# A change to a kernel

A Trainium2 kernel in raw Bass. Each change is traced through the code before it is run; then its result is given, and at the end why.

## The inputs

From the reference program:

~~~python
D_MODEL = 2048
BATCH = 1
SEQ = 256
DEPTH = 1
CHUNK = 64
MIX_WIDTH = D_MODEL
POOL_WIDTH = MIX_WIDTH // 2
POOL_WINDOWS = (2, 4, 8, 16)
POOL_GROUP = POOL_WIDTH // len(POOL_WINDOWS)
HGRN_WIDTH = MIX_WIDTH - POOL_WIDTH
HGRN_HEAD_DIM = 128
HGRN_HEADS = HGRN_WIDTH // HGRN_HEAD_DIM
IN_WIDTH = POOL_WIDTH + 4 * HGRN_WIDTH
D_FF = 4 * D_MODEL
EPS = 1e-6
GRID_W = 64
CTX_LEN = 256
N_MIXERS = 3
N_MOD = 6
NEG_INF = -1e30
D_FF_2 = 5632
FFN_CONV = 3
CHUNK_2 = 128
A_WIDTH = 2 * D_MODEL
A_GROUPS = 16
NA_HEADS = 16
NA_HEAD_DIM = D_MODEL // NA_HEADS
NA_KH_MAX = 8
NA_KW = 16
RNN_WIDTH = D_MODEL
RNN_HEADS = 16
RNN_HEAD_DIM = RNN_WIDTH // RNN_HEADS
RNN_CONV = 4
RG_C = 8.0
N_A_LAYERS = (DEPTH + N_MIXERS - 1) // N_MIXERS
N_B_LAYERS = (DEPTH + N_MIXERS - 2) // N_MIXERS
N_C_LAYERS = (DEPTH + N_MIXERS - 3) // N_MIXERS
_drawn_inputs = setup_inputs
def setup_inputs(seed=0):
    out = dict(first_inputs(seed))
    for name, value in second_inputs(seed + 1).items():
        if name != "x":
            out[name + "_2"] = value
    return out
def setup_inputs(seed=0):
    import zlib
    import numpy as np
    out = dict(_drawn_inputs(seed))
    spreads = {}
    factors = {'pool_b': 4.947,
     'ada_b_2': 2.673,
     'ffn_conv_b_2': 7.666,
     'a_g_v_2': 3.61,
     'a_b_s_2': 2.764}
    for name, (base, spread) in spreads.items():
        noise = np.random.default_rng([zlib.crc32(name.encode()), seed]).standard_normal(out[name].shape)
        drawn = base * np.exp(spread * noise) if base else spread * noise
        out[name] = jnp.asarray(drawn.astype(out[name].dtype))
    for name, factor in factors.items():
        out[name] = (out[name] * factor).astype(out[name].dtype)
    return out
~~~

## The kernel

This version passes the check below. Parts that the changes do not touch are left out, as marked.

~~~python
import concourse.bass as bass
from concourse import mybir
from contextlib import ExitStack
F32 = mybir.dt.float32
F32R = mybir.dt.float32r
I32 = mybir.dt.int32
ACT = mybir.ActivationFunctionType
ALU = mybir.AluOpType
AX = mybir.AxisListType
P = 128
T = 256
D = 2048
KT = D // P
NC = 512
MT = NC // P
UK = 2
UW = UK * NC
RING = 4
# ... lines 19 to 34 left out
G_MLP = 14
G_AV = G_MLP + 32
G_AU = G_AV + 8
G_FF = G_AU + 16
# ... lines 39 to 45 left out
ADA_PER_VEC = 32
H_A, H_F = 16, 24
S_X, S_MIX, S_X1, S_MLP, S_X2, S_ATT, S_END = range(7)
# ... lines 49 to 64 left out
def build(nc, xt, wstream, astream, adab, gains, rows, gvrow, cwp, bsp, wsT, poolw, poolp, lbl, masks, corr,
          eye_in, out):
    ctx = ExitStack()
    with ctx:
        ctx.enter_context(nc.sbuf_tensor("slab", [P, SPAN // 4], F32))
# ... lines 70 to 76 left out
        def place(name, offset, shape, dt=F32):
            return nc.alloc_sbuf_tensor_at(name, shape, dt, offset=offset)
        sem = lambda n: ctx.enter_context(nc.semaphore(n))
        KB = 1024
# ... lines 81 to 83 left out
        xs = place("xs", region(32 * KB), [P, KT, 2 * T], F32R)
        o_hs = region(32 * KB)
        hs = place("hs", o_hs, [P, KT, 2 * T], F32R)
# ... lines 87 to 90 left out
        o_vs = region(4 * KB)
        o_t = region(10 * KB)
        xn = place("xn", o_t, [P, 3, 2, T])
        rsw = place("rsw", o_t, [P, 2, P])
# ... lines 95 to 100 stand in the diff
        acc = place("acc", o_out, [P, 2, D])
        ws = place("ws", o_out, [P, 16, P])
        gate2 = place("gate2", o_out + 8 * KB, [P, D])
        vtok = place("vtok", o_v, [P, 2, AV])
# ... lines 105 to 107 left out
        zt = place("zt", o_v + 16 * KB, [P, MT, T])
        gt = place("gt", o_v + 20 * KB, [P, MT, T])
        zs = place("zs", o_v + 24 * KB, [P, 2, MT, T])
# ... lines 111 to 145 left out
        ones = place("ones", region(512), [P, P])
# ... lines 147 to 154 left out
        rs = place("rs", region(64), [P, 7, 2])
# ... lines 156 to 163 left out
        bank = [ctx.enter_context(nc.psum_tensor(f"bank{i}", [P, NC], F32)) for i in range(4)]
        mis = [ctx.enter_context(nc.psum_tensor(f"mis{i}", [P, NC], F32)) for i in range(4)]
# ... lines 166 to 181 left out
        bank_free = sem("bank_free")
        tok_ready = sem("tok_ready")
        tr_done = sem("tr_done")
        hid_hi = sem("hid_hi")
        hid_lo = sem("hid_lo")
# ... lines 187 to 197 left out
        y_ready = sem("y_ready")
# ... lines 199 to 201 left out
        ss_ready = sem("ss_ready")
        var_ready = sem("var_ready")
        sd_ready = sem("sd_ready")
        rs_ready = sem("rs_ready")
# ... lines 206 to 211 stand in the diff
        xs_hi = sem("xs_hi")
        xs_lo = sem("xs_lo")
        tile_t = sem("tile_t")
        tile_hi = sem("tile_hi")
# ... lines 216 to 256 left out
        def span_at(l):
            return 4 * T - 2 * (4 * T // LEVELS[l])
        def halves(ap, m):
            return ap.rearrange("p (n s m) -> p n s m", s=2, m=m)
# ... lines 261 to 267 stand in the diff
            if j == G_DT:
                return first_unit(j) + 10
            return G_OUT * GU + 12 if j == G_OUT else first_unit(j) + units_of(j)
        block = ctx.enter_context(nc.Block())
        @block.sync
        def _(sp):
# ... lines 274 to 283 left out
            def row(r, dst):
                sp.dma_start(dst[:, :], rows[r:r + 1, :].to_broadcast([P, D])).then_inc(row_arrived[r], 16)
            def spatial_part(g):
                sp.dma_start(ws[:, 2 * g:2 * g + 2, :], wsT[:, 2 * g:2 * g + 2, :]).then_inc(ws_arrived, 16)
            def gv_part(g):
                sp.dma_start(gvb[:, :], gvrow[0:1, g * NC:(g + 1) * NC].to_broadcast([P, NC])).then_inc(gv_arrived, 16)
# ... lines 290 to 347 left out
        def _(pe):
# ... lines 349 to 392 left out
            def token_half(src, kt0, n, last, o, b):
                slot = n % RING
                h = slice(b * P, (b + 1) * P)
                l = slice(T + b * P, T + (b + 1) * P)
                for k in range(UK):
                    c = slice(k * NC, (k + 1) * NC)
# ... lines 399 to 406 left out
            def group(j, src, token=True, wait=None, between=None, by_halves=False, second=None):
                n, units = first_unit(j), units_of(j)
                if j >= 2:
                    pe.wait_ge(bank_free, 2 * j if j == G_FF else 2 * j - 2)
                for u in range(units):
                    if wait:
                        pe.wait_ge(*wait(u))
                    if by_halves and u == units - 1:
                        last_unit(src, UK * u, n + u, [sum_bank(j, b)[:, :] for b in range(2)])
# ... lines 416 to 422 stand in the diff
                    if between:
                        between(u)
            def to_features(z, i):
# ... lines 426 to 431 left out
                elif i >= 4:
                    pe.wait_ge(tm_ready, 7 * (z - 2) + i - 4) if i > 4 else pe.wait_ge(tile_t, 2 * (z - 2) + 2)
                for k in range(2):
                    for b in range(2):
                        o = mis[i % 4][:, k * T + b * P:k * T + (b + 1) * P]
# ... lines 437 to 442 left out
            def normed(z):
                def wait(u):
                    if z < 2:
                        return xs_lo, 8 * z + u + 1
                    return (xs_lo, 16 + 7 * (z - 2) + u) if u else (tile_lo, 2 * (z - 2) + 1)
                return wait
            def entering(z):
                def between(u):
                    if u + 3 < 8:
                        to_features(z, u + 3)
                return between
# ... lines 454 to 461 stand in the diff
                                          t1[:, b, m * P:(m + 1) * P], eye[:, :])
                    if m % 2:
                        mm.then_inc(tr_done, 1)
            def level(hf, it):
                m, b = LEVELS[it - 1], mis[it % 2]
# ... lines 467 to 473 left out
                else:
                    pe.wait_ge(h_both, hf * (len(LEVELS) - 1) + it)
                    for h in range(4):
                        k = slice(h * P, (h + 1) * P)
# ... lines 478 to 480 left out
            def diagonal(hf):
# ... lines 482 to 484 left out
                for s in range(8):
                    h, tt = s // 2, s % 2
                    mm = pe.matmul(mis[2 + tt][:, h * P:(h + 1) * P], kk[:, h * T + tt * P:h * T + (tt + 1) * P],
                                   qq[:, 4 * hf + h, tt * P:(tt + 1) * P], start=True, stop=True)
                mm.then_inc(h_sc, 1)
            def turn():
                pe.wait_ge(h_evac, 2 * ITEMS)
                pe.wait_ge(bank_free, 12)
# ... lines 493 to 495 left out
            def weigh():
                pe.wait_ge(h_turned, 2)
                for hh in range(HEADS):
                    hf, h = hh // 4, hh % 4
                    c = slice(h * P, (h + 1) * P)
                    v = [vv[:, s, hh * P:(hh + 1) * P] for s in range(2)]
                    pe.matmul(mis[hf][:, c], sc[:, hf, 0, h, :], v[0], start=True, stop=True)
                    pe.matmul(mis[2 + hf][:, c], sc[:, hf, 2, h, :], v[0], start=True, stop=False)
                    mm = pe.matmul(mis[2 + hf][:, c], sc[:, hf, 1, h, :], v[1], start=False, stop=True)
                mm.then_inc(h_o, 1)
            def pool():
# ... lines 507 to 509 left out
                for e in range(POOLT):
                    for k in range(2):
                        mm = pe.matmul(mis[e // 2][:, (e % 2) * T:(e % 2 + 1) * T],
# ... lines 513 to 515 left out
            def heads_to_features(hf):
                pe.wait_ge(h_y, hf + 1)
                pe.wait_ge(mix_t, 4)
                for hh in range(4 * hf, 4 * hf + 4):
                    for b in range(2):
                        mm = pe.transpose(mis[hh // 2][:, (hh % 2) * T + b * P:(hh % 2) * T + (b + 1) * P],
                                          oo[:, b, hh * P:(hh + 1) * P], eye[:, :])
                    if hh % 2:
                        mm.then_inc(h_tr, 1)
# ... lines 525 to 532 stand in the diff
            pe.wait_ge(cst, 1)
            busy(12, ones)
            pe.wait_ge(first_arrived, 32)
            enter(0)
            work = {}
            for hf, j0 in ((0, 2), (1, 4)):
                for it in range(ITEMS):
                    work[(j0 + (it + ITEM_AT) // GU, (it + ITEM_AT) % GU)] = (hf, it)
            for j in range(G_OUT):
                def between(u, j=j):
# ... lines 543 to 549 stand in the diff
                    if (j, u) == (6, 1):
                        turn()
                    if (j, u) == (6, 3):
                        weigh()
                    if (j, u) == (8, 5):
                        pool()
                    if (j, u) == (9, 6):
                        heads_to_features(0)
                group(j, xs, token=j in (4, 5, 8, 9), wait=normed(0), between=between)
            for i in range(2 * GU):
                g, u = i // (GU // 2) % 2, i % (GU // 2) + i // GU * (GU // 2)
                if u == 0:
                    pe.wait_ge(bank_free, 2 * (G_OUT + g) - 2)
                pe.wait_ge(mix_lo, u + 1)
                token_unit(hs, UK * u, G_OUT * GU + i, u == 0, u == GU - 1, bank[2 * g:2 * g + 2])
                if i == 5:
                    heads_to_features(1)
            for g in (2, 3):
                group(G_OUT + g, hs, by_halves=g == 3)
            pe.wait_ge(mix_lo, 8)
            busy(14, eye)
# ... lines 571 to 592 stand in the diff
                def between(u, g=g):
                    if g == 0:
                        entering(2)(u)
                group(G_AV + g, xs, wait=normed(2), between=between, second=None if g else (tile_lo, 2))
# ... lines 597 to 603 stand in the diff
                                       start=True, stop=True)
                mm.then_inc(mixs_ready, 1)
            for half in range(2):
                for p in range(4):
                    g = 4 * half + p
# ... lines 609 to 615 stand in the diff
                            spatial(g)
                    group(G_AU + 8 * half + p, xs, wait=normed(2), between=between)
                for g in range(4):
# ... lines 619 to 625 stand in the diff
            enter(3)
            for c in range(3):
                ups = 8 if c < 2 else 6
                for p in range(ups):
                    group(G_FF + 12 * c + p, xs, token=False, wait=normed(3),
                          between=entering(3) if c == 0 and p == 0 else None,
                          second=None if c or p else (tile_lo, 4))
                if c < 2:
                    for g in range(4):
                        group(G_FF + 12 * c + ups + g, hs, wait=lambda u: (hid_lo, 2 * (H_F + 4 * c) + u + 1))
            hid = lambda u: (hid_lo, 2 * (H_F + 8) + u + 1)
            for i in range(2 * DTU):
                g, u = (i // 4 % 2, i % 4) if i < 8 else ((i - 8) // 2, 4 + i % 2)
                j = G_DT + g
                if u == 0:
                    pe.wait_ge(bank_free, 2 * j - 2)
                pe.wait_ge(*hid(u))
                token_unit(hs, UK * u, first_unit(G_DT) + i, u == 0, u == DTU - 1, [sum_bank(j, b) for b in range(2)])
            group(G_DT + 2, hs, wait=hid)
            j = G_DT + 3
            pe.wait_ge(bank_free, 2 * j - 2)
            for u in range(2):
                token_unit(hs, UK * u, first_unit(j) + u, u == 0, False, [sum_bank(j, b) for b in range(2)])
            for u in range(2, DTU):
                pe.wait_ge(lo_ready, first_unit(j) + u + 1)
                mm = token_half(hs, UK * u, first_unit(j) + u, u == DTU - 1, sum_bank(j, 0)[:, :], 0)
            mm.then_inc(half_ready, 1)
            for u in range(2, DTU):
                token_half(hs, UK * u, first_unit(j) + u, u == DTU - 1, sum_bank(j, 1)[:, :], 1).then_inc(unit_used, 1)
        @block.scalar
        def _(act):
# ... lines 657 to 664 left out
            def square_sum(dst, src, total):
# ... lines 666 to 668 left out
                act.activation(dst, src, ACT.Square, accum_out=total).then_inc(sq_step, 1)
            def split(n):
# ... lines 671 to 676 left out
                act.activation(whi[:, slot, :], raw[:, slot, :], ACT.Copy).then_inc(hi_ready, 1)
            def body(j, evac, after=None, done=0, last=True):
                units = units_of(j)
                for i in range(units):
                    if i == units - 1 and evac:
                        evac()
                    if i >= done and (last or i < units - 1):
                        split(first_unit(j) + RING + i)
                    if after:
                        after(i)
            def sqrt_table():
                act.activation(cell(), one[:, :], ACT.Sqrt)
            def sums_read(s):
                act.activation(cell(), one[:, :], ACT.Copy).then_inc(ss_ready, 1)
            def root(s):
                act.wait_ge(var_ready, s + 1)
                act.activation(sd[:, s, :], var[:, s, :], ACT.Sqrt, bias=eps[:, :], scale=1.0 / D
                               ).then_inc(sd_ready, 1)
            def feature_tmp(z, i):
# ... lines 696 to 700 left out
                for k in range(2):
                    t = 2 * i + k
                    ins = act.activation(t1[:, i % 2, k * T:(k + 1) * T], mis[i % 4][:, k * T:(k + 1) * T], ACT.Identity,
                                         scale=geff[:, t:t + 1], bias=mod[:, 2 * (z - 2), t:t + 1])
                ins.then_inc(tm_ready, 1)
            def scaled_features(z, j, after):
                for i in range(8):
                    act.wait_ge(xt_done, 8 * z + i + 1)
                    for k in range(2):
                        t = 2 * i + k
                        ins = act.activation(xs[:, t, 0:T], mis[i % 4][:, k * T:(k + 1) * T], ACT.Copy,
                                             scale=gain[:, z, t:t + 1])
                    ins.then_inc(xs_hi, 1)
                    after(i)
                    if 2 <= i < 2 + RING:
                        split(first_unit(j) + RING + i - 2)
            def features(z, j, first=None):
                act.wait_ge(xt_done, 8 * z + 1)
                for k in range(2):
                    o = t1[:, 0, k * T:(k + 1) * T]
                    act.activation(o, mis[0][:, k * T:(k + 1) * T], ACT.Identity, scale=geff[:, k:k + 1],
                                   bias=mod[:, 2 * (z - 2), k:k + 1]).then_inc(tile_t, 1)
                    act.wait_ge(tile_t, 2 * (z - 2) + k + 1)
                    act.activation(xs[:, k, 0:T], o, ACT.Copy).then_inc(tile_hi, 1)
                for i in range(8):
                    if 0 < i < 7:
                        feature_tmp(z, i + 1)
                    if i:
                        act.wait_ge(tm_ready, 7 * (z - 2) + i)
                        act.activation(xs[:, 2 * i:2 * i + 2, 0:T], tiles(t1[:, i % 2, :]), ACT.Copy).then_inc(xs_hi, 1)
                    if i == 0:
                        feature_tmp(z, 1)
                    if first:
                        first(i)
                    if 2 <= i < 2 + RING:
# ... lines 736 to 742 stand in the diff
                act.wait_ge(bank_free, 4 * hf + 4)
                if hf:
                    act.wait_ge(h_ff, 1)
                act.activation(sgf[:, :], fg[:, 4 * hf:4 * hf + 4, :], ACT.Sigmoid).then_inc(h_sg, 1)
            def both(hf, it):
# ... lines 748 to 753 left out
                for a in range(2):
                    ins = act.activation(o[:, :, :, a, :], k[:, :, a, :, a, :], ACT.Copy)
# ... lines 756 to 759 left out
            def head_squares(hf):
                act.wait_ge(h_og, hf + 1)
                c = slice(hf * NC, (hf + 1) * NC)
                act.activation(sq8[:, :, c], oo[:, :, c], ACT.Square).then_inc(h_sq, 1)
                sqrt_table()
            def head_roots(hf):
                act.wait_ge(h_ss, hf + 1)
                h4 = slice(4 * hf, 4 * hf + 4)
                act.activation(hv[:, :, h4], hv[:, :, h4], ACT.Sqrt, bias=eps[:, :], scale=1.0 / HD).then_inc(h_sd, 1)
# ... lines 769 to 773 left out
            def mix_heads(i):
                act.wait_ge(h_tr, i + 1)
                for k in range(2):
                    hh = 2 * i + k
                    ins = act.activation(hs[:, 8 + hh, 0:T], mis[i][:, k * T:(k + 1) * T], ACT.Copy,
                                         scale=pp[:, 2, hh:hh + 1])
# ... lines 780 to 801 left out
            for j in range(G_OUT):
                def after(i, j=j):
                    if (j, i) == (0, 4):
                        root(S_X)
                    if (j, i) == (1, 0):
                        act.wait_ge(rsb_made, 1)
                        act.activation(rsb[:, :], mis[3][:, 0:T], ACT.Copy).then_inc(rsb_ready, 1)
# ... lines 809 to 815 left out
                    if (j, i) == (6, 1):
                        act.wait_ge(h_turn, 1)
                        for c in range(2):
                            act.activation(vv[:, 1, c * NC:(c + 1) * NC], mis[c][:, :], ACT.Copy).then_inc(h_turned, 1)
# ... lines 820 to 840 left out
                def evac(j=j):
# ... lines 842 to 846 left out
                    act.wait_ge(rs_ready, S_X + 1)
                    act.wait_ge(bank_free, 2 * j)
                    act.wait_ge(unit_used, evac_at(j))
                    for b in range(2):
                        act.activation(dst[:, b, :], bank[2 * (j % 2) + b][:, :], kind, scale=rs[:, S_X, b:b + 1]
                                       ).then_inc(bank_free, 1)
                body(j, evac if j in (4, 5, 8, 9) else None, after=after, done=RING if j == 0 else 0)
            def mix_squares(g):
# ... lines 855 to 857 left out
                for b in range(2):
                    if g == 3 and b == 0:
                        act.wait_ge(half_ready, 1)
                    elif g == 3:
                        act.wait_ge(unit_used, evac_at(j))
                    square_sum(t0[:, b, :], bank[2 * (j % 2) + b][:, :], ssq[:, S_MIX, b, g:g + 1])
                if g == 3:
                    sums_read(S_MIX)
            for g in range(4):
                def after(i, g=g):
# ... lines 868 to 877 left out
                body(G_OUT + g, (lambda g=g: mix_squares(g)) if g else None, after=after, last=g < 3)
            root(S_MIX)
            split(first_unit(G_MLP) + RING - 1)
            scaled_features(1, G_MLP, lambda i: None)
# ... lines 882 to 898 stand in the diff
                    square_sum(wide[:, 0:NC], acc[:, b, g * NC:(g + 1) * NC], ssq[:, S_MLP, b, g:g + 1])
                if g == 3:
                    sums_read(S_MLP)
            for q in range(4):
# ... lines 903 to 922 stand in the diff
                         last=not (q == 3 and g == 3))
            root(S_MLP)
            for c in range(4):
# ... lines 926 to 929 left out
            root(S_X2)
            split(first_unit(G_AV) + RING - 1)
            features(2, G_AV)
            def gelu_v(j, g):
                act.wait_ge(unit_used, evac_at(j))
                for b in range(2):
                    dst = vtok[:, b, g * NC:(g + 1) * NC]
                    act.activation(dst, bank[2 * (j % 2) + b][:, :], ACT.Gelu_apprx_tanh).then_inc(bank_free, 1)
                    act.wait_ge(bank_free, 2 * j + b + 1)
                    square_sum(t0[:, b, :], dst, ssv[:, b, g:g + 1])
            for g in range(8):
                body(G_AV + g, lambda: gelu_v(G_AV + g, g), done=RING if g == 0 else 0)
            act.activation(cell(), one[:, :], ACT.Copy).then_inc(ssv_ready, 1)
            act.wait_ge(var_v, 1)
            act.activation(rv[:, :], rv[:, :], ACT.Sqrt, bias=eps[:, :], scale=1.0 / AV).then_inc(sd_v, 1)
# ... lines 945 to 951 stand in the diff
            def gated_squares(s, g, before):
                for b in range(2):
                    act.wait_ge(gx_ready, before + 2 * g + b + 1)
# ... lines 955 to 957 left out
            for half in range(2):
                for p in range(4):
                    g = 4 * half + p
                    body(G_AU + 8 * half + p, lambda: gelu_u(G_AU + 8 * half + p, g),
                         after=lambda i: hidden_hi(H_A + g - 1, 4 * (p - 1), 2) if i == 3 and p else None)
                for g in range(4):
                    def after(i, g=g):
                        if i == 3 and g == 0:
                            hidden_hi(H_A + 4 * half + 3, 12, 2)
                        if half and g == 3 and i == 5:
                            sqrt_table()
                    body(G_AU + 8 * half + 4 + g, (lambda g=g: gated_squares(S_ATT, g, 0)) if half else None,
                         after=after, last=not (half and g == 3))
            root(S_ATT)
            split(first_unit(G_FF) + RING - 1)
            features(3, G_FF)
            def low_parts(j):
                act.wait_ge(unit_used, evac_at(j))
                for m in range(MT):
                    act.activation(zs[:, j % 2, m, :], (bank, mis)[j % 2][m][:, T:], ACT.Copy).then_inc(zl_ready, 1)
            def centre(j, pair, off):
                if off == 0:
                    act.wait_ge(hid_lo, 2 * (H_F + pair))
                for b in range(2):
                    act.wait_ge(bank_free, 2 * j + b + 1)
# ... lines 983 to 997 left out
            def value(i, j, pair, tile):
                if i == 0:
                    centre(j, pair, FF2T)
                if i in (2, 3):
                    b = i - 2
                    act.wait_ge(prod_ready, pair * 2 + b + 1)
                    act.activation(hs[:, tile + 2 * b:tile + 2 * b + 2, 0:T], tiles(t1[:, b, :]), ACT.Copy
                                   ).then_inc(hid_hi, 1)
            for c in range(3):
                ups = 8 if c < 2 else 6
                for p in range(ups // 2):
                    j, pair = G_FF + 12 * c + 2 * p, 4 * c + p
                    body(j, None, after=lambda i: value(i, j - 1, pair - 1, 4 * (p - 1)) if p else None,
                         done=RING if j == G_FF else 0)
# ... lines 1012 to 1014 left out
                for g in range(4):
                    def after(i, g=g):
# ... lines 1017 to 1023 left out
            for b in range(2):
# ... lines 1025 to 1030 left out
                act.wait_ge(rs_ready, S_END + 1 + b)
# ... lines 1032 to 1034 left out
        def _(dve):
# ... lines 1036 to 1047 left out
            def ada(k):
                v, t, half = k // ADA_PER_VEC, k % ADA_PER_VEC // 2, k % 2
# ... lines 1050 to 1054 left out
            def body(j, evac, after=None, done=0, last=True, before=None):
                units = units_of(j)
                for i in range(units):
                    if before:
                        before(i)
                    if i == units - 1 and evac:
                        evac()
                    if i >= done and (last or i < units - 1):
                        split(first_unit(j) + RING + i)
                    if (k := ada_tile(j, i)) is not None:
                        ada(k)
                    if after:
                        after(i)
            def ada_take(v, behind):
# ... lines 1069 to 1071 left out
                dve.tensor_tensor(mod[:, v, :], asum[:, :], ab[:, v, :], ALU.add).then_inc(mod_ready, 1)
            def variance(s, w):
                dve.wait_ge(ss_ready, s + 1)
                dve.tensor_reduce(var[:, s, :], ssq[:, s, :, 0:w], AX.X, ALU.add).then_inc(var_ready, 1)
            def inverse(s):
                dve.wait_ge(sd_ready, s + 1)
                dve.reciprocal(rs[:, s, :], sd[:, s, :]).then_inc(rs_ready, 1)
                dve.wait_ge(rs_ready, s + 1)
# ... lines 1080 to 1092 left out
            def first_lo(z):
                for k in range(2):
                    dve.wait_ge(tile_hi, 2 * (z - 2) + k + 1)
                    dve.tensor_tensor(xs[:, k, T:2 * T], t1[:, 0, k * T:(k + 1) * T], xs[:, k, 0:T].bitcast(F32),
                                      ALU.subtract).then_inc(tile_lo, 1)
            def features_lo(z, i):
                dve.wait_ge(xs_hi, 16 + 7 * (z - 2) + i)
                dve.tensor_tensor(xs[:, 2 * i:2 * i + 2, T:2 * T], tiles(t1[:, i % 2, :]),
                                  xs[:, 2 * i:2 * i + 2, 0:T].bitcast(F32), ALU.subtract).then_inc(xs_lo, 1)
# ... lines 1102 to 1122 left out
            def hidden_lo(hg, tile, pair):
                for m in range(2):
                    dve.wait_ge(hid_hi, 2 * hg + m + 1)
                    c = slice(tile + 2 * m, tile + 2 * m + 2)
                    dve.tensor_tensor(hs[:, c, T:2 * T], tiles(mis[pair + m][:, :]), hs[:, c, 0:T].bitcast(F32),
                                      ALU.subtract).then_inc(hid_lo, 1)
            def prep(hf):
# ... lines 1130 to 1145 left out
                dve.tensor_tensor(qe[:, :], qh, fft[:, :], ALU.mult).then_inc(h_ops, 1)
            def grow(hf, it):
# ... lines 1148 to 1162 left out
                dve.tensor_tensor(q, q, of[:, :, 0, :].to_broadcast([P, n, m]), ALU.mult).then_inc(h_ops, 1)
# ... lines 1164 to 1184 left out
            def pooled(part):
                if part == 0:
                    dve.wait_ge(bank_free, 16)
# ... lines 1188 to 1218 left out
            def gate_heads(hf):
                c = slice(hf * NC, (hf + 1) * NC)
                dve.wait_ge(bank_free, 2 * (8 + hf) + 2)
                dve.wait_ge(h_oc, 1)
                dve.tensor_tensor(oo[:, :, c], oo[:, :, c], sgt[:, :, c], ALU.mult).then_inc(h_og, 1)
# ... lines 1224 to 1245 left out
            def bounds():
# ... lines 1247 to 1250 left out
                dve.tensor_tensor(lb2[:, 1, :], lb2[:, 1, :], lbm[:, :], ALU.subtract).then_inc(lb_s, 1)
# ... lines 1252 to 1266 left out
            def scaled_out(j):
                dve.wait_ge(rsb_ready, 1)
                dve.wait_ge(bank_free, 2 * j)
                dve.wait_ge(unit_used, evac_at(j))
                f = rsb[:, :].rearrange("p (o t) -> p o t", o=1).to_broadcast([P, 2, T])
                for b in range(2):
                    dve.tensor_tensor(dsts[j](b), tiles(bank[2 * (j % 2) + b][:, :]), f, ALU.mult).then_inc(bank_free, 1)
            for j in range(G_OUT):
                def after(i, j=j):
# ... lines 1276 to 1283 left out
                    if (j, i) == (0, 5):
# ... lines 1285 to 1287 left out
                        ins.then_inc(rsw_ready, 1)
# ... lines 1289 to 1321 left out
            def take_mix(g):
                j = G_OUT + g
                for b in range(2):
                    dve.wait_ge(sq_step, SQ_MIX + 2 * g + b + 1)
                    dve.tensor_tensor(acc[:, b, g * NC:(g + 1) * NC], bank[2 * (j % 2) + b][:, :],
                                      gmix[:, g * NC:(g + 1) * NC], ALU.mult).then_inc(bank_free, 1)
            for g in range(4):
                def after(i, g=g):
# ... lines 1330 to 1338 left out
                    if i == 19:
                        dve.wait_ge(sig_ready, 1)
                        link(dve.tensor_tensor(silu_c[:, :], silu_c[:, :], sig_c[:, :], ALU.mult))
# ... lines 1342 to 1344 left out
                body(G_OUT + g, (lambda g=g: take_mix(g)) if g else None, after=after, last=g < 3)
            variance(S_MIX, 4)
            inverse(S_MIX)
            dve.wait_ge(bank_free, 2 * G_MLP)
            def joined(i):
                if i < 2:
                    normed_sum(S_MIX, i * T, T).then_inc(xn_ready, 1)
# ... lines 1352 to 1365 stand in the diff
                    dve.wait_ge(unit_used, evac_at(j))
                for b in range(2):
                    if g == 3 and b == 0:
                        dve.wait_ge(half_ready, 2)
# ... lines 1370 to 1376 stand in the diff
                    dve.tensor_tensor(o, o, gmlp[:, g * NC:(g + 1) * NC], ALU.mult).then_inc(bank_free, 1)
            for q in range(4):
# ... lines 1379 to 1396 stand in the diff
                            if q == 2:
                                dve.wait_ge(row_arrived[ROW_MLP], 16)
                            if q == 3:
                                dve.scalar_tensor_tensor(out=geff[:, :], in0=mod[:, 1, :], scalar=1.0, in1=gain[:, 2, :],
                                                         op0=ALU.add, op1=ALU.mult)
                    body(j, (lambda: take_mlp(j, g)) if q == 3 else (lambda: add_up(j, q, g)), after=after,
                         last=not (q == 3 and g == 3))
            variance(S_MLP, 4)
            inverse(S_MLP)
            dve.wait_ge(bank_free, 2 * G_AV)
            for h in range(2):
                for b in range(2):
                    o = x[:, b, h * 1024:(h + 1) * 1024]
                    dve.scalar_tensor_tensor(out=o, in0=acc[:, b, h * 1024:(h + 1) * 1024], scalar=rs[:, S_MLP, b:b + 1],
                                             in1=o, op0=ALU.mult, op1=ALU.add).then_inc(x_new, 1)
            variance(S_X2, 2)
            inverse(S_X2)
            dve.wait_ge(x_new, 4)
            features(2, lambda i: normalised(2, S_X2, i), G_AV,
                     then=lambda i: split(first_unit(G_AV) + RING - 1) if i == 0 else None)
            for g in range(8):
                body(G_AV + g, None, done=RING if g == 0 else 0,
                     after=lambda i: ada_take(3, first_unit(G_AV + 1) + RING + i) if (g, i) == (1, 7) else None)
            dve.wait_ge(ssv_ready, 1)
            dve.tensor_reduce(rv[:, :], ssv[:, :, :], AX.X, ALU.add).then_inc(var_v, 1)
            dve.wait_ge(sd_v, 1)
            link(dve.reciprocal(rv[:, :], rv[:, :]))
            def scaled_v(g):
# ... lines 1425 to 1427 left out
                for b in range(2):
                    ins = dve.scalar_tensor_tensor(out=vs[:, b, :], in0=vtok[:, b, g * NC:(g + 1) * NC],
                                                   scalar=rv[:, b:b + 1], in1=gvb[:, :], op0=ALU.mult, op1=ALU.mult)
# ... lines 1431 to 1437 stand in the diff
                        c = slice(s * T, (s + 1) * T)
                        ins = dve.scalar_tensor_tensor(out=t1[:, b, c], in0=mis[b][:, c],
                                                       scalar=bs[:, 2 * g + s:2 * g + s + 1], in1=t0[:, b, c],
                                                       op0=ALU.add, op1=ALU.mult)
                ins.then_inc(tok_ready, 1)
            def gated_last(j, g, gate):
                for b in range(2):
# ... lines 1445 to 1449 left out
                    dve.tensor_tensor(t0[:, b, :], sum_bank(j, b)[:, :], gate[:, g * NC:(g + 1) * NC], ALU.mult
                                      ).then_inc(bank_free, 1)
                    dve.wait_ge(bank_free, 2 * j + b + 1)
                    dve.tensor_tensor(o, o, t0[:, b, :], ALU.add).then_inc(gx_ready, 1)
            def gated(j, g, gate, squared):
                dve.wait_ge(unit_used, evac_at(j))
                for b in range(2):
                    dve.tensor_tensor(t0[:, b, :], sum_bank(j, b)[:, :], gate[:, g * NC:(g + 1) * NC], ALU.mult
                                      ).then_inc(bank_free, 1)
                for b in range(2):
                    o = x[:, b, g * NC:(g + 1) * NC]
                    dve.wait_ge(bank_free, 2 * j + b + 1)
                    ins = dve.tensor_tensor(o, o, t0[:, b, :], ALU.add)
                    if squared:
                        ins.then_inc(gx_ready, 1)
            for half in range(2):
                for p in range(4):
                    g, j = 4 * half + p, G_AU + 8 * half + p
                    def after(i, p=p, g=g):
# ... lines 1469 to 1475 left out
                for g in range(4):
                    j = G_AU + 8 * half + 4 + g
                    def after(i, j=j, g=g):
# ... lines 1479 to 1482 left out
                    body(j, (lambda: gated_last(j, g, gate2)) if half and g == 3 else (lambda: gated(j, g, gate2, half)),
                         after=after, last=not (half and g == 3))
# ... lines 1485 to 1491 left out
            def sums_of_parts(j, pair, off):
                for m in range(MT):
                    z = zs[:, j % 2, m, :]
                    dve.wait_ge(zl_ready, (2 * pair + (1 if off else 0)) * MT + m + 1)
                    ins = dve.tensor_tensor(z, (bank, mis)[j % 2][m][:, 0:T], z, ALU.add)
                    if m % 2:
                        ins.then_inc(bank_free, 1)
# ... lines 1499 to 1511 left out
            def gate(i, j, pair):
                if i < 2:
                    taps(i, j, pair, 0)
                elif i < 4:
# ... lines 1516 to 1518 left out
                    dve.tensor_tensor(g2, g2, zt[:, 2 * b:2 * b + 2, :], ALU.mult).then_inc(gate_ready, 1)
# ... lines 1520 to 1523 left out
            def product_lo(b, pair, tile):
                dve.wait_ge(hid_hi, 2 * (H_F + pair) + b + 1)
                c = slice(tile + 2 * b, tile + 2 * b + 2)
                dve.tensor_tensor(hs[:, c, T:2 * T], tiles(t1[:, b, :]), hs[:, c, 0:T].bitcast(F32), ALU.subtract
                                  ).then_inc(hid_lo, 1)
# ... lines 1529 to 1534 left out
            for c in range(3):
                ups = 8 if c < 2 else 6
                for p in range(ups // 2):
                    j, pair = G_FF + 12 * c + 2 * p, 4 * c + p
                    body(j, None, after=lambda i: value(i, j - 1, pair - 1, 4 * (p - 1)) if p else None,
                         done=RING if j == G_FF else 0)
# ... lines 1541 to 1543 left out
                for g in range(4):
                    jd = G_FF + 12 * c + ups + g
                    def after(i, g=g):
# ... lines 1547 to 1561 left out
            for b in range(2):
# ... lines 1563 to 1566 left out
                dve.tensor_tensor(t0[:, b, :], sum_bank(j, b)[:, :], gate5[:, last], ALU.mult).then_inc(bank_free, 1)
                dve.wait_ge(bank_free, 2 * j + b + 1)
                dve.tensor_tensor(x[:, b, last], x[:, b, last], t0[:, b, :], ALU.add).then_inc(gx_ready, 1)
                dve.wait_ge(ss_ready, S_END + 1 + b)
                dve.tensor_reduce(var[:, S_END, b:b + 1], ssq[:, S_END, b:b + 1, :], AX.X, ALU.add).then_inc(var_ready, 1)
                dve.wait_ge(sd_ready, S_END + 1 + b)
                dve.reciprocal(rs[:, S_END, b:b + 1], sd[:, S_END, b:b + 1]).then_inc(rs_ready, 1)
                dve.wait_ge(rs_ready, S_END + 1 + b)
# ... lines 1575 to 1661 left out
~~~

## The check

Each version is built for the chip and then run in the instruction-level simulator with its race detector on. The run must end, and the outputs must be finite and agree with the reference within bounds. A version can fail by a data race, a semaphore race, a deadlock, NaN or inf, wrong values, a read of memory that it has not written, or a refusal by the build. The simulator fills memory that was never written with NaN and refuses most reads of bytes that still belong to an earlier tile.

## Change 1, to the kernel above

~~~diff
--- before.py
+++ after.py
@@ -95,6 +95,8 @@
         rsb = place("rsb", o_t + KB, [P, T])
         t0 = place("t0", o_t + 2 * KB, [P, 2, NC])
         t1 = place("t1", o_t + 6 * KB, [P, 2, NC])
+        up_t = place("up_t", o_t + 2 * KB, [P, MT, T])
+        up_r = place("up_r", o_t + 6 * KB, [P, MT, T])
         gvb = place("gvb", o_t, [P, NC])
         wide = place("wide", o_vs, [P, 2 * NC])
         vs = place("vs", o_vs, [P, 2, NC])
@@ -206,6 +208,9 @@
         xn_ready = sem("xn_ready")
         xt_done = sem("xt_done")
         tm_ready = sem("tm_ready")
+        up_low = sem("up_low")
+        up_relu = sem("up_relu")
+        up_square = sem("up_square")
         rsw_ready = sem("rsw_ready")
         rsb_made = sem("rsb_made")
         rsb_ready = sem("rsb_ready")
@@ -261,7 +266,7 @@
         def tiles(ap):
             return ap.rearrange("p (a t) -> p a t", a=2)
         def sum_bank(j, b):
-            if j < G_FF:
+            if not (G_MLP <= j < G_AV or j >= G_FF):
                 return bank[2 * (j % 2) + b]
             return (bank, mis)[j % 2][b]
         def evac_at(j):
@@ -416,7 +421,7 @@
                     elif token:
                         token_unit(src, UK * u, n + u, u == 0, u == units - 1, [sum_bank(j, b) for b in range(2)],
                                    None if u else second)
-                    elif j >= G_FF:
+                    elif j >= G_MLP:
                         wide_unit(UK * u, n + u, u == 0, u == units - 1, (bank, mis)[j % 2], None if u else second)
                     else:
                         feature_unit(UK * u, n + u, u == 0, u == units - 1, 2 * (j % 2))
@@ -454,8 +459,8 @@
             def enter(z):
                 for i in range(3):
                     to_features(z, i)
-            def hidden_to_features(hg, pair):
-                pe.wait_ge(tok_ready, hg + 1)
+            def hidden_to_features(g, pair):
+                pe.wait_ge(tok_ready, g + 1)
                 for m in range(MT):
                     for b in range(2):
                         mm = pe.transpose(mis[pair + m // 2][:, (m % 2) * T + b * P:(m % 2) * T + (b + 1) * P],
@@ -525,8 +530,8 @@
             def busy(times, operand):
                 for _ in range(times):
                     pe.matmul(mis[3][:, 0:P], operand[:, :], operand[:, :], start=True, stop=True)
-            def rs_row():
-                pe.wait_ge(rsw_ready, 1)
+            def rs_row(n):
+                pe.wait_ge(rsw_ready, n)
                 for b in range(2):
                     mm = pe.matmul(mis[3][:, b * P:(b + 1) * P], rsw[:, b, :], eye[:, :], start=True, stop=True)
                 mm.then_inc(rsb_made, 1)
@@ -543,7 +548,7 @@
                     if j == 0:
                         entering(0)(u)
                         if u == 7:
-                            rs_row()
+                            rs_row(1)
                     if (j, u) in work:
                         hf, it = work[(j, u)]
                         level(hf, it) if it else diagonal(hf)
@@ -571,22 +576,18 @@
             enter(1)
             for q in range(4):
                 for p in range(4):
-                    j, hg = G_MLP + 8 * q + p, 4 * q + p
-                    def between(u, q=q, p=p, hg=hg):
+                    j = G_MLP + 8 * q + p
+                    def between(u, q=q, p=p):
                         if q == 0 and p == 0:
                             entering(1)(u)
-                        if u == 2 and p:
-                            if hg >= 3:
-                                pe.wait_ge(hid_lo, 2 * (hg - 2))
-                            hidden_to_features(hg - 1, 2 * ((hg - 1) % 2))
-                    group(j, xs, wait=normed(1), between=between)
+                            if u == 6:
+                                rs_row(2)
+                    if q == 0 and p == 1:
+                        pe.wait_ge(rsb_ready, 2)
+                    group(j, xs, token=False, wait=normed(1), between=between)
                 for g in range(4):
                     j = G_MLP + 8 * q + 4 + g
-                    def between(u, q=q, g=g):
-                        if g == 0 and u == 2:
-                            pe.wait_ge(hid_lo, 2 * (4 * q + 2))
-                            hidden_to_features(4 * q + 3, 2)
-                    group(j, hs, wait=lambda u: (hid_lo, 8 * q + u + 1), between=between, by_halves=q == 3 and g == 3)
+                    group(j, hs, wait=lambda u: (hid_lo, 8 * q + u + 1), by_halves=q == 3 and g == 3)
             busy(42, eye)
             enter(2)
             for g in range(8):
@@ -597,7 +598,7 @@
             def spatial(g):
                 pe.wait_ge(vs_ready, g + 1)
                 if g:
-                    pe.wait_ge(tok_ready, H_A + g)
+                    pe.wait_ge(tok_ready, g)
                 for b in range(2):
                     for s in range(2):
                         mm = pe.matmul(mis[b][:, s * T:(s + 1) * T], ws[:, 2 * g + s, :], vs[:, b, s * T:(s + 1) * T],
@@ -609,7 +610,7 @@
                     def between(u, p=p, g=g):
                         if u == 2 and p:
                             pe.wait_ge(hid_lo, 2 * (H_A + g - 1))
-                            hidden_to_features(H_A + g - 1, 2)
+                            hidden_to_features(g - 1, 2)
                         if u == 4:
                             if not g:
                                 pe.wait_ge(ws_arrived, 16 * 8)
@@ -619,7 +620,7 @@
                     def between(u, g=g):
                         if g == 0 and u == 2:
                             pe.wait_ge(hid_lo, 2 * (H_A + 4 * half + 3))
-                            hidden_to_features(H_A + 4 * half + 3, 2)
+                            hidden_to_features(4 * half + 3, 2)
                     group(G_AU + 8 * half + 4 + g, hs, wait=lambda u: (hid_lo, 2 * (H_A + 4 * half) + u + 1),
                           between=between, by_halves=half == 1 and g == 3)
             busy(18, eye)
@@ -736,7 +737,7 @@
                         split(first_unit(j) + RING + i - 2)
             def hidden_hi(hg, tile, pair):
                 for m in range(2):
-                    act.wait_ge(tr_done, 2 * hg + m + 1)
+                    act.wait_ge(tr_done, 2 * (hg - H_A) + m + 1)
                     act.activation(hs[:, tile + 2 * m:tile + 2 * m + 2, 0:T], tiles(mis[pair + m][:, :]), ACT.Copy
                                    ).then_inc(hid_hi, 1)
             def prep(hf):
@@ -882,17 +883,19 @@
             def x_squares(s, h):
                 for b in range(2):
                     square_sum(wide[:, :], x[:, b, h * 1024:(h + 1) * 1024], ssq[:, s, b, h:h + 1])
-            def relu2(j, hg):
+            def up_low_parts(j, hg):
                 act.wait_ge(unit_used, evac_at(j))
                 if hg:
-                    act.wait_ge(tr_done, 2 * hg)
-                for b in range(2):
-                    act.activation(t0[:, b, :], bank[2 * (j % 2) + b][:, :], ACT.Relu, scale=rs[:, S_X1, b:b + 1]
-                                   ).then_inc(bank_free, 1)
-                for b in range(2):
-                    act.wait_ge(bank_free, 2 * j + b + 1)
-                    ins = act.activation(t1[:, b, :], t0[:, b, :], ACT.Square)
-                ins.then_inc(tok_ready, 1)
+                    act.wait_ge(hid_lo, 2 * hg)
+                for m in range(MT):
+                    act.activation(up_t[:, m, :], (bank, mis)[j % 2][m][:, T:], ACT.Copy).then_inc(up_low, 1)
+            def up_squares(hg, tile):
+                act.wait_ge(up_relu, hg + 1)
+                act.activation(up_t[:, :, :], up_r[:, :, :], ACT.Square).then_inc(up_square, 1)
+                act.wait_ge(up_square, hg + 1)
+                for m in range(2):
+                    act.activation(hs[:, tile + 2 * m:tile + 2 * m + 2, 0:T], up_t[:, 2 * m:2 * m + 2, :], ACT.Copy
+                                   ).then_inc(hid_hi, 1)
             def y_squares(g):
                 for b in range(2):
                     act.wait_ge(y_ready, 2 * g + b + 1)
@@ -903,20 +906,23 @@
                 for p in range(4):
                     j, hg = G_MLP + 8 * q + p, 4 * q + p
                     def after(i, j=j, p=p, hg=hg):
-                        if j == G_MLP and i in (4, 5):
-                            x_squares(S_X1, i - 4)
-                            if i == 5:
+                        if j == G_MLP and i in (3, 4):
+                            x_squares(S_X1, i - 3)
+                            if i == 4:
                                 sums_read(S_X1)
+                        if j == G_MLP and i == 5:
+                            root(S_X1)
                         if j == G_MLP and i == 6:
-                            root(S_X1)
-                            act.wait_ge(rs_ready, S_X1 + 1)
-                        if i == 3 and p:
-                            hidden_hi(hg - 1, 4 * (p - 1), 2 * ((hg - 1) % 2))
-                    body(j, lambda: relu2(j, hg), after=after, done=RING if j == G_MLP else 0)
+                            act.wait_ge(rsb_made, 2)
+                            act.activation(rsb[:, :], mis[3][:, 0:T], ACT.Copy).then_inc(rsb_ready, 1)
+                        if i == 1 and p:
+                            up_squares(hg - 1, 4 * (p - 1))
+                    body(j, None, after=after, done=RING if j == G_MLP else 0)
+                    up_low_parts(j, hg)
                 for g in range(4):
                     def after(i, q=q, g=g):
-                        if i == 3 and g == 0:
-                            hidden_hi(4 * q + 3, 12, 2)
+                        if i == 1 and g == 0:
+                            up_squares(4 * q + 3, 12)
                         if q == 3 and g == 3 and i == 5:
                             sqrt_table()
                     body(G_MLP + 8 * q + 4 + g, (lambda g=g: y_squares(g)) if q == 3 else None, after=after,
@@ -945,7 +951,7 @@
             def gelu_u(j, g):
                 act.wait_ge(unit_used, evac_at(j))
                 if g:
-                    act.wait_ge(tok_ready, H_A + g)
+                    act.wait_ge(tok_ready, g)
                 for b in range(2):
                     act.activation(t0[:, b, :], bank[2 * (j % 2) + b][:, :], ACT.Gelu_apprx_tanh
                                    ).then_inc(bank_free, 1)
@@ -1352,14 +1358,34 @@
                 elif i % 2 == 0:
                     normed_sum(S_MIX, i * T, NC).then_inc(xn_ready, 2)
             features(1, joined, G_MLP, first=lambda i: split(first_unit(G_MLP) + RING - 1) if i == 0 else None)
+            def up_sums(j, hg):
+                for m in range(MT):
+                    dve.wait_ge(up_low, hg * MT + m + 1)
+                    ins = dve.tensor_tensor(up_t[:, m, :], (bank, mis)[j % 2][m][:, 0:T], up_t[:, m, :], ALU.add)
+                    if m % 2:
+                        ins.then_inc(bank_free, 1)
+            def up_relus(j, hg):
+                dve.wait_ge(bank_free, 2 * j + 2)
+                dve.wait_ge(rsb_ready, 2)
+                if hg:
+                    dve.wait_ge(up_square, hg)
+                f = rsb[:, :].rearrange("p (o t) -> p o t", o=1).to_broadcast([P, MT, T])
+                dve.scalar_tensor_tensor(out=up_r[:, :, :], in0=up_t[:, :, :], scalar=0.0, in1=f,
+                                         op0=ALU.max, op1=ALU.mult).then_inc(up_relu, 1)
+            def up_lo(hg, tile):
+                for m in range(2):
+                    dve.wait_ge(hid_hi, 2 * hg + m + 1)
+                    c = slice(tile + 2 * m, tile + 2 * m + 2)
+                    dve.tensor_tensor(hs[:, c, T:2 * T], up_t[:, 2 * m:2 * m + 2, :], hs[:, c, 0:T].bitcast(F32),
+                                      ALU.subtract).then_inc(hid_lo, 1)
             def add_up(j, q, g):
                 dve.wait_ge(unit_used, evac_at(j))
                 for b in range(2):
                     o = acc[:, b, g * NC:(g + 1) * NC]
                     if q:
-                        ins = dve.tensor_tensor(o, bank[2 * (j % 2) + b][:, :], o, ALU.add)
+                        ins = dve.tensor_tensor(o, sum_bank(j, b)[:, :], o, ALU.add)
                     else:
-                        ins = dve.tensor_copy(o, bank[2 * (j % 2) + b][:, :])
+                        ins = dve.tensor_copy(o, sum_bank(j, b)[:, :])
                     ins.then_inc(bank_free, 1)
             def take_mlp(j, g):
                 if g < 3:
@@ -1370,7 +1396,7 @@
                     elif g == 3:
                         dve.wait_ge(unit_used, evac_at(j))
                     o = acc[:, b, g * NC:(g + 1) * NC]
-                    dve.tensor_tensor(o, bank[2 * (j % 2) + b][:, :], o, ALU.add).then_inc(y_ready, 1)
+                    dve.tensor_tensor(o, sum_bank(j, b)[:, :], o, ALU.add).then_inc(y_ready, 1)
                 for b in range(2):
                     o = acc[:, b, g * NC:(g + 1) * NC]
                     dve.wait_ge(sq_step, SQ_MLP + 2 * g + b + 1)
@@ -1379,18 +1405,26 @@
                 for p in range(4):
                     j, hg = G_MLP + 8 * q + p, 4 * q + p
                     def after(i, j=j, p=p, hg=hg):
+                        if j == G_MLP and i == 4:
+                            variance(S_X1, 2)
                         if j == G_MLP and i == 5:
-                            variance(S_X1, 2)
-                        if j == G_MLP and i == 6:
                             inverse(S_X1)
-                        if i == 3 and p:
-                            hidden_lo(hg - 1, 4 * (p - 1), 2 * ((hg - 1) % 2))
+                            for b in range(2):
+                                ins = dve.tensor_scalar(rsw[:, b, :], ones[:, :], rs[:, S_X1, b:b + 1], None, ALU.mult)
+                            ins.then_inc(rsw_ready, 1)
+                        if i == 0 and p:
+                            up_relus(j - 1, hg - 1)
+                        if i == 2 and p:
+                            up_lo(hg - 1, 4 * (p - 1))
                     body(j, None, after=after, done=RING if j == G_MLP else 0)
+                    up_sums(j, hg)
                 for g in range(4):
                     j = G_MLP + 8 * q + 4 + g
                     def after(i, j=j, q=q, g=g):
-                        if i == 3 and g == 0:
-                            hidden_lo(4 * q + 3, 12, 2)
+                        if i == 0 and g == 0:
+                            up_relus(j - 1, 4 * q + 3)
+                        if i == 2 and g == 0:
+                            up_lo(4 * q + 3, 12)
                         if g == 3 and i == 4:
                             if q < 3:
                                 ada_take(q, first_unit(j) + RING + i)
@@ -1431,7 +1465,7 @@
                 ins.then_inc(vs_ready, 1)
             def spatial_gate(j, g):
                 dve.wait_ge(mixs_ready, g + 1)
-                dve.wait_ge(tr_done, 2 * (H_A + g))
+                dve.wait_ge(tr_done, 2 * g)
                 for b in range(2):
                     dve.wait_ge(bank_free, 2 * j + b + 1)
                     for s in range(2):
~~~

### Trace

1. Hunks in order.
- New SBUF names `up_t` (o_t+2 KB, over `t0`) and `up_r` (o_t+6 KB, over `t1`), each [128,4,256] fp32, 4 KB.
- New semaphores `up_low`, `up_relu`, `up_square`.
- `sum_bank`: MLP groups 14..45 alternate `bank`/`mis` by j%2.
- `group`: non-token groups with j >= 14 use `wide_unit`.
- `hidden_to_features`: argument renamed.
- `rs_row(n)` waits `rsw_ready` n, writes `mis[3][:, 0:256]`; first call passes 1.
- PE MLP loop: transposes and their `hid_lo`/`tok_ready` waits removed; `rs_row(2)` at j=14, u=6; `rsb_ready` 2 before j=15; up groups `token=False`.
- `tok_ready`, `tr_done` counts drop `H_A` (five PE/ACT hunks, one DVE hunk).
- ACT: `relu2` replaced by `up_low_parts`, `up_squares`; S_X1 statistics one trip earlier; `rsb` copy at i=6.
- DVE: `up_sums`, `up_relus`, `up_lo`; `add_up`, `take_mlp` read `sum_bank`; `rsw` rewritten at i=5.

2. Banks. Even j uses `bank`, odd j uses `mis`: j=14 bank[0..3], j=15 mis[0..3], down j=18 bank[0..1], j=19 mis[0..1]. `group` waits `bank_free` 2j-2, meaning group j-2 is evacuated. `up_sums` adds 2 per group (m=1,3), the second after the last bank read, so the count stays 2 per group. Increments in this range now all come from DVE in j order. Is the first wait enough? j=14 waits 26, which covers group 12 only, while group 13 sits in bank[2:4], which `wide_unit` now writes at u=0. The printed special case is only `2 * j if j == G_FF`. However u=0 also waits `xs_lo` 9 (`normed(1)`), which DVE raises inside `features(1, ...)`, after `dve.wait_ge(bank_free, 2 * G_MLP)` = 28. That line orders take_mix(3), and through `sq_step` the ACT squares, before the write. The increment itself is in left-out lines.

3. Leaving the range. j=46 (bank[0:2]) waits 90; j=47 (bank[2:4]) waits 92; the last writer of bank[2:4] is up group 40. j=45 holds mis[0], mis[1]; `enter(2)` writes mis[0..2]. DVE passes `bank_free` 92 before `normalised(2, ...)`; the wait of `to_features` on that is left out. `busy(42, eye)` writes `mis[3][:, 0:P]` with no wait. The last readers of mis[3] are those of up group 41; PE waited `bank_free` 84 before j=43, and 84 is group 41's second increment. Ordered.

4. `rs_row(2)` at j=14, u=6. `entering(1)` issues to_features(1, u+3): i=3 and i=7 use mis[3], i=7 at u=4. Question: are ACT's and DVE's reads of tile 7 finished when `rs_row(2)` writes mis[3]? At u=6 PE has waited only `xs_lo` 15; tile 7 gives 16. The first call sits at u=7, after `xs_lo` 8, so this is a weaker position. `rs_row` waits `rsw_ready` 2, raised by DVE at body i=5, after `inverse(S_X1)`, which waits `sd_ready` from ACT's `root(S_X1)`. For DVE reads: `inverse` contains `dve.wait_ge(rs_ready, s + 1)` on a later DVE instruction than the tile-7 read. For ACT reads: tile 7's low part needs ACT's `xs_hi` 16 in the pattern `features_lo` shows, and `root` comes later on ACT. The Trainium skill, "PSUM — Partial Sum Buffer", states the ScalarE and VectorE queues are strict FIFO. The DVE z=1 feature code is left out. The chain orders it through later same-engine increments rather than a direct `xs_lo` 16.

5. Cycle check at j=14. DVE i=4 `variance(S_X1, 2)` waits `ss_ready` from ACT i=4; ACT i=5 `root` waits `var_ready`; DVE i=5 `inverse`, `rsw`; PE `rs_row(2)`; ACT i=6 waits `rsb_made` 2. With first unit n, split at trip i fills unit n+4+i, whose slot needs unit n+i used. ACT trips 4, 5, 6 need units n+4..n+6; PE issues unit u=6 before `between(6)`. DVE trip 5 needs n+5. Units n+4..n+7 were split earlier (`first_unit(j) + RING + i - 2` gives n+4..n+7 for i=2..5). No cycle. PE j=15 waits `rsb_ready` 2, so the ACT read of mis[3] precedes j=15's write. Other mis banks: `xs_lo` 16 at u=7.

6. `rsw` (o_t, 1 KB) and `rsb` (o_t+1 KB) overlay `xn`, 6 KB from o_t. `rsw` was read by `rs_row(1)`, ahead of the z=1 transposes on PE; ACT waited `xt_done` 16 in `scaled_features`, then `root` → `sd_ready` → DVE's `rsw` write. Ordered. `rsw` reads `rs[:, S_X1]` after the `rs_ready` wait; `ones` has been written since the start. The old `rsb` readers, `scaled_out`, are on DVE before `rsw_ready` 2.

7. `up_t` cycle. hg=0: ACT writes after `unit_used`; earlier users (such as `t0` in `mix_squares`; `x_squares` writes `wide`) are behind step 6's chain. `up_sums` waits `up_low` hg*4+m+1, so ACT's read of bank m ends before DVE reads bank m; ACT meanwhile is on another bank. `up_relus` waits `bank_free` 2j+2 (30 for j=14), its own sums. ACT `up_squares` overwrites `up_t` after `up_relu` hg+1; copies wait `up_square`. `up_lo` waits `hid_hi` 2hg+m+1. Next `up_low_parts` waits `hid_lo` 2hg, the last read of `up_t`. `up_r` is rewritten after `up_square` hg. For hg=15, j=41: `up_low` 61..64, `bank_free` 84, `hid_hi` 31, 32, matching `2 * H_A` = 32. For `up_relus(j - 1, 4q+3)` at j=18: wait 36, group 17's sums. Correct.

8. `hs` overwrite. hg=4 (j=22) writes tiles 0..3 after `up_relu` 5, behind `up_sums` of j=22, behind `unit_used` for j=22, after down groups 18..21. The tensor-engine notes of the Trainium skill, "TensorE: Matmul & The Clock Gate", state matmuls finish in program order. Down j=18 waits `hid_lo` u+1; values 7, 8 come at DVE trip 2, needing only units up to n+2. No cycle.

9. Counts after removal. `tok_ready` now starts at `spatial_gate`: g gives g+1; `hidden_to_features(g - 1)` waits g. `tr_done`: 2 per call; `hidden_hi` uses hg-16; `spatial_gate` 2g. `hidden_lo` uses `hid_hi`, unchanged. All printed users are rebased. Later `xn`, `t1` writes follow PE's `hid_lo` 32 and `bank_free` 92.

10. Operands and values. `up_sums` has one PSUM input; `up_relus` is SBUF only, broadcast as in `scaled_out`. max(a,0)·rs equals relu(rs·a) for rs>0, with `rsb` holding token t in column t. `wide_unit` takes no source; its halves are summed as in `low_parts`/`sums_of_parts`; its body is left out. `evac_at` for j=14..45 returns first_unit+units, and `up_low_parts` follows `body`, whose last split needs the same unit.

11. No certain fault appears in the printed lines. The riskiest new access is `rs_row(2)` writing mis[3] at u=6, closed by `pe.wait_ge(rsw_ready, n)` through `inverse(S_X1)`; next is j=14's write of bank[2:4], closed by `dve.wait_ge(bank_free, 2 * G_MLP)`. A pass is expected, with a data race as the residual risk.

Verdict before the run: it passes the check (chance of passing: 70 in 100).

### Result

The version passed the check. It also gave the right result on a Trainium2 chip.

## Why change 1 passed

A near version read memory that it had not written, or went out of bounds:

~~~text
RuntimeError: Attempt to read data for sbuf tensor t1_59 (id: 17) accessed memory that's potentially conflicting with
  - up_r_61 (line 78, 
~~~

From that version to this one:

~~~diff
--- before.py
+++ after.py
@@ -892,5 +892,5 @@
             def up_squares(hg, tile):
                 act.wait_ge(up_relu, hg + 1)
-                act.activation(t0[:, :, :], t1[:, :, :], ACT.Square).then_inc(up_square, 1)
+                act.activation(up_t[:, :, :], up_r[:, :, :], ACT.Square).then_inc(up_square, 1)
                 act.wait_ge(up_square, hg + 1)
                 for m in range(2):
~~~

The change places `up_t` over the bytes of `t0` and `up_r` over those of `t1`, so every read in the new MLP path must use the name that last wrote the bytes. `up_relus` writes `out=up_r[:, :, :]`; `up_squares` waits `act.wait_ge(up_relu, hg + 1)` and reads the same name in `act.activation(up_t[:, :, :], up_r[:, :, :], ACT.Square)`.

The near version had `act.activation(t0[:, :, :], t1[:, :, :], ACT.Square)`. Its source `t1` covers the same 4 KB at `o_t + 6 * KB`, last written as `up_r`, and the message names that pair: a read of `t1_59` "potentially conflicting with" `up_r_61`. The rule comes from the check and the message: the simulator refuses most reads under one name of bytes that belong to another. The waits are the same in both versions and both names walk the same 1024 elements per partition in the same order, so the near version would likely be right on a chip (not run).

The passing kernel still reads `t1`, for example in `hidden_to_features`, but there `spatial_gate` first writes `out=t1[:, b, c]` and raises `tok_ready`.

The trace in hindsight. The forecast was right. Step 7 decided it by following writes and reads of `up_t` and `up_r` with their waits, though it never named the same-name rule that the near version broke. Step 2's "which `wide_unit` now writes at u=0" and step 10's summed halves rested on the left-out `wide_unit`. Steps 2, 3 and 4 rested on left-out DVE feature code and `to_features` waits. The pass with the race detector settles the doubts about `rs_row(2)` on `mis[3]` and group 14 on `bank[2:4]` for the simulator; the chip run gave the right result.

To carry over. When a change places a new tensor name over the bytes of an existing one, check each read in the new path against the name of the last write to those bytes, and check that later reads under the old name follow a fresh write under that name.
